# Order of the ALPHA rescale in the ScalarE half of the layer norm, and how the first conv input-projection units are grouped on TensorE

A Trainium2 kernel in raw Bass, reviewed for correctness before it was run.

## The reference

~~~python
import jax, jax.numpy as jnp
from jax import lax
import numpy as np
D_MODEL = 1024
BATCH = 1
SEQ = 256
DEPTH = 2
N_META = 16
N_MIXERS = 2
D_FF = 2816
CONV_WIDTH = 3
GLA_HEADS = 4
GLA_DK = D_MODEL // 2
GLA_DV = D_MODEL
GLA_HEAD_K = GLA_DK // GLA_HEADS
GLA_HEAD_V = GLA_DV // GLA_HEADS
GLA_GATE_RANK = 16
GLA_GATE_NORMALIZER = 16.0
GLA_CHUNK = 64
DEEPNORM_ALPHA = (2.0 * DEPTH) ** 0.25
DEEPNORM_BETA = (8.0 * DEPTH) ** -0.25
LN_EPS = 1e-5
RMS_EPS = 1e-6
N_CONV_LAYERS = (DEPTH + 1) // 2
N_GLA_LAYERS = DEPTH // 2
kernel_name = "hybrid_shortconv_gla_macaron_deepnorm"
def layer_norm(x, gain, bias):
    xf = x.astype(jnp.float32)
    mu = jnp.mean(xf, axis=-1, keepdims=True)
    var = jnp.mean(jnp.square(xf - mu), axis=-1, keepdims=True)
    y = (xf - mu) * lax.rsqrt(var + LN_EPS) * gain.astype(jnp.float32) + bias.astype(jnp.float32)
    return y.astype(x.dtype)
def swiglu_ffn(h, w_in, w_out):
    gate, up = jnp.split(h @ w_in, 2, axis=-1)
    return (jax.nn.silu(gate) * up) @ w_out
def short_conv_mixer(h, w_in, w_conv, w_out):
    bgate, cgate, u = jnp.split(h @ w_in, 3, axis=-1)
    u = cgate * u
    L = u.shape[1]
    up = jnp.pad(u, ((0, 0), (CONV_WIDTH - 1, 0), (0, 0)))
    conv = w_conv[0] * up[:, 0:L]
    for tap in range(1, CONV_WIDTH):
        conv = conv + w_conv[tap] * up[:, tap:tap + L]
    return (bgate * conv) @ w_out
def gla_mixer(h, w_in, w_gate_up, b_gate, norm_w, w_out):
    bsz, L, _ = h.shape
    f32 = jnp.float32
    splits = [GLA_DK, 2 * GLA_DK, 2 * GLA_DK + GLA_DV, 2 * GLA_DK + 2 * GLA_DV]
    q, k, v, g, gz = jnp.split(h @ w_in, splits, axis=-1)
    log_a = jax.nn.log_sigmoid((gz @ w_gate_up + b_gate).astype(f32)) / GLA_GATE_NORMALIZER
    q = q.astype(f32) * (GLA_HEAD_K ** -0.5)
    k = k.astype(f32)
    v = v.astype(f32)
    pad = (-L) % GLA_CHUNK
    padw = ((0, 0), (pad, 0), (0, 0))
    q, k, v, log_a = (jnp.pad(t, padw) for t in (q, k, v, log_a))
    Lp = L + pad
    nc = Lp // GLA_CHUNK
    def to_chunks(t, d):
        return t.reshape(bsz, nc, GLA_CHUNK, GLA_HEADS, d).transpose(1, 0, 3, 2, 4)
    q = to_chunks(q, GLA_HEAD_K)
    k = to_chunks(k, GLA_HEAD_K)
    v = to_chunks(v, GLA_HEAD_V)
    b = jnp.cumsum(to_chunks(log_a, GLA_HEAD_K), axis=3)
    b_ref = b[:, :, :, GLA_CHUNK // 2:GLA_CHUNK // 2 + 1, :]
    b_last = b[:, :, :, -1:, :]
    scores = jnp.einsum('nbhik,nbhjk->nbhij', q * jnp.exp(b - b_ref), k * jnp.exp(b_ref - b))
    causal = jnp.tril(jnp.ones((GLA_CHUNK, GLA_CHUNK), dtype=bool))
    scores = jnp.where(causal, scores, 0.0)
    o_intra = jnp.einsum('nbhij,nbhjv->nbhiv', scores, v)
    q_inter = q * jnp.exp(b)
    k_state = k * jnp.exp(b_last - b)
    decay = jnp.exp(b_last[:, :, :, 0, :])
    def step(state, xs):
        qi, ks, vi, dec = xs
        o = jnp.einsum('bhck,bhkv->bhcv', qi, state)
        state = dec[..., None] * state + jnp.einsum('bhck,bhcv->bhkv', ks, vi)
        return state, o
    s0 = jnp.zeros((bsz, GLA_HEADS, GLA_HEAD_K, GLA_HEAD_V), f32)
    _, o_inter = lax.scan(step, s0, (q_inter, k_state, v, decay))
    o = (o_intra + o_inter).transpose(1, 0, 3, 2, 4).reshape(bsz, Lp, GLA_HEADS, GLA_HEAD_V)[:, pad:]
    o = o * lax.rsqrt(jnp.mean(jnp.square(o), axis=-1, keepdims=True) + RMS_EPS) * norm_w.astype(f32)
    o = o.reshape(bsz, L, GLA_DV).astype(h.dtype) * jax.nn.silu(g)
    return o @ w_out
def setup_inputs(seed: int = 0) -> dict:
    key = jax.random.key(seed)
    ks = jax.random.split(key, 16)
    nrm = jax.random.normal
    D, F = D_MODEL, D_FF
    gla_in_width = 2 * GLA_DK + 2 * GLA_DV + GLA_GATE_RANK
    return {
        "x": nrm(ks[0], (BATCH, SEQ, D), jnp.float32),
        "meta_tokens": nrm(ks[1], (N_META, D), jnp.float32),
        "ln_gain": 1.0 + 0.02 * nrm(ks[2], (DEPTH, 3, D), jnp.float32),
        "ln_bias": 0.02 * nrm(ks[3], (DEPTH, 3, D), jnp.float32),
        "ffn_w_in": nrm(ks[4], (DEPTH, 2, D, 2 * F), jnp.float32) * D ** -0.5,
        "ffn_w_out": nrm(ks[5], (DEPTH, 2, F, D), jnp.float32) * (F ** -0.5 * DEEPNORM_BETA),
        "conv_w_in": nrm(ks[6], (N_CONV_LAYERS, D, 3 * D), jnp.float32) * D ** -0.5,
        "conv_w": nrm(ks[7], (N_CONV_LAYERS, CONV_WIDTH, D), jnp.float32) * CONV_WIDTH ** -0.5,
        "conv_w_out": nrm(ks[8], (N_CONV_LAYERS, D, D), jnp.float32) * (D ** -0.5 * DEEPNORM_BETA),
        "gla_w_in": nrm(ks[9], (N_GLA_LAYERS, D, gla_in_width), jnp.float32) * D ** -0.5,
        "gla_w_gate_up": nrm(ks[10], (N_GLA_LAYERS, GLA_GATE_RANK, GLA_DK), jnp.float32) * GLA_GATE_RANK ** -0.5,
        "gla_b_gate": 0.01 * nrm(ks[11], (N_GLA_LAYERS, GLA_DK), jnp.float32),
        "gla_norm_w": 1.0 + 0.02 * nrm(ks[12], (N_GLA_LAYERS, GLA_HEAD_V), jnp.float32),
        "gla_w_out": nrm(ks[13], (N_GLA_LAYERS, GLA_DV, D), jnp.float32) * (GLA_DV ** -0.5 * DEEPNORM_BETA),
    }
def reference(x, meta_tokens, ln_gain, ln_bias, ffn_w_in, ffn_w_out, conv_w_in, conv_w, conv_w_out,
              gla_w_in, gla_w_gate_up, gla_b_gate, gla_norm_w, gla_w_out):
    bsz = x.shape[0]
    meta = jnp.broadcast_to(meta_tokens[None].astype(x.dtype), (bsz, N_META, D_MODEL))
    h = jnp.concatenate([meta, x], axis=1)
    for i in range(DEPTH):
        h = layer_norm(DEEPNORM_ALPHA * h + 0.5 * swiglu_ffn(h, ffn_w_in[i, 0], ffn_w_out[i, 0]),
                       ln_gain[i, 0], ln_bias[i, 0])
        j = i // N_MIXERS
        if i % N_MIXERS == 0:
            mix = short_conv_mixer(h, conv_w_in[j], conv_w[j], conv_w_out[j])
        else:
            mix = gla_mixer(h, gla_w_in[j], gla_w_gate_up[j], gla_b_gate[j], gla_norm_w[j], gla_w_out[j])
        h = layer_norm(DEEPNORM_ALPHA * h + mix, ln_gain[i, 1], ln_bias[i, 1])
        h = layer_norm(DEEPNORM_ALPHA * h + 0.5 * swiglu_ffn(h, ffn_w_in[i, 1], ffn_w_out[i, 1]),
                       ln_gain[i, 2], ln_bias[i, 2])
    return h[:, N_META:]
_drawn_inputs = setup_inputs
def setup_inputs(seed=0):
    import zlib
    import numpy as np
    out = dict(_drawn_inputs(seed))
    spreads = {}
    factors = {'gla_b_gate': 8.0, 'gla_norm_w': 8.0}
    for name, (base, spread) in spreads.items():
        noise = np.random.default_rng([zlib.crc32(name.encode()), seed]).standard_normal(out[name].shape)
        drawn = base * np.exp(spread * noise) if base else spread * noise
        out[name] = __import__('jax').numpy.asarray(drawn.astype(out[name].dtype))
    for name, factor in factors.items():
        out[name] = (out[name] * factor).astype(out[name].dtype)
    return out
~~~

## The kernel before

This version passed the check below.

Parts that the change does not touch are left out, as marked.

~~~python
from contextlib import ExitStack
import concourse.bass as bass
from concourse import mybir
F32 = mybir.dt.float32
F32R = mybir.dt.float32r
ALU = mybir.AluOpType
ACT = mybir.ActivationFunctionType
P = 128
LN_EPS = 1e-5
RMS_EPS = 1e-6
RING = 6
KU = 8
WARM = (4, 4, 8)
def hybrid_trunk(nc, x, meta_tokens, ln_gain, ln_bias, ffn_w_in, ffn_w_out, conv_w_in, conv_w,
                 conv_w_out, gla_w_in, gla_w_gate_up, gla_b_gate, gla_norm_w, gla_w_out, out):
    _, SEQ, D = x.shape
    META = meta_tokens.shape[0]
    DEPTH = ln_gain.shape[0]
    F = ffn_w_out.shape[2]
    TAPS = conv_w.shape[1]
    RANK, DK = gla_w_gate_up.shape[1:]
    T = META + SEQ
    KD = D // P
    KF = F // P
    HEADS = DK // P
    VT = KD // HEADS
    HV = VT * P
    CH = 64
    NC = SEQ // CH
    KT0 = META + (NC - 1) * CH
    ALPHA = (2.0 * DEPTH) ** 0.25
    SETS = 3
    assert D == KU * P and META < CH // 2 and gla_norm_w.shape[1] == HV and DEPTH == 2
    FFN_IN, FFN_OUT = 2 * KF, 3 * KD
    K_PARTS = [(0, 8), (8, 16), (16, KF)]
    GLA_TILES = 1 + KD // 2 + KD // 2 + KD + KD
# ... lines 37 to 41 left out
    UNITS = at
    CONV_PARTS = (1, 2, 0)
    FFN_NORM = [0, 2, 3, 5]
    CONV_NORM, GLA_NORM = 1, 4
    LAST_NORM = 3 * DEPTH - 1
    ctx = ExitStack()
    with ctx:
        def sb(name, shape, dt=F32):
            return ctx.enter_context(nc.sbuf_tensor(name, shape, dt))
        def sem(name):
            return ctx.enter_context(nc.semaphore(name))
# ... lines 53 to 56 left out
        x_lo = sb("x_lo", [P, KD, T], F32R)
        resid = sb("resid", [P, KD, T])
        consts = sb("consts", [P, 6 * KD * 2 + TAPS * KD + VT])
        ident = sb("ident", [P, P])
# ... lines 61 to 75 left out
        scaled = sb("scaled", [P, 3, T])
        h_f = sb("h_f", [P, 3, T])
        silu_g = sb("silu_g", [P, SETS, T])
        prod = sb("prod", [P, SETS, T])
        with ExitStack() as inner:
            mid_hi = inner.enter_context(nc.sbuf_tensor("mid_hi", [P, KF, T], F32R))
            mid_lo = inner.enter_context(nc.sbuf_tensor("mid_lo", [P, KF, T], F32R))
        with ExitStack() as first:
            x_tok = first.enter_context(nc.sbuf_tensor("x_tok", [P, SEQ // P, D], F32))
            meta_tok = first.enter_context(nc.sbuf_tensor("meta_tok", [META, D], F32))
            const_rows = first.enter_context(nc.sbuf_tensor("const_rows", [P, P], F32))
        with ExitStack() as final:
            out_tok = final.enter_context(nc.sbuf_tensor("out_tok", [P, SEQ // P, D], F32))
        with ExitStack() as conv:
            cu = conv.enter_context(nc.sbuf_tensor("cu", [P, 2, TAPS - 1 + T], F32))
            u_sb = conv.enter_context(nc.sbuf_tensor("u_sb", [P, 2, T], F32))
            conv_t = conv.enter_context(nc.sbuf_tensor("conv_t", [P, 2, T], F32))
            yc_hi = conv.enter_context(nc.sbuf_tensor("yc_hi", [P, KD, T], F32R))
            yc_lo = conv.enter_context(nc.sbuf_tensor("yc_lo", [P, KD, T], F32R))
        gla = ctx.enter_context(ExitStack())
        def gb(name, shape, dt=F32):
            return gla.enter_context(nc.sbuf_tensor(name, shape, dt))
# ... lines 98 to 103 left out
        BLOCKS = 1 + NC // 2
# ... lines 105 to 108 left out
        silu_out = gate_area[:, 1, 0:KD * SEQ].rearrange("p (m t) -> p m t", m=KD)
        b_sb = h_f
        d_ref = scaled[:, :, 0:SEQ]
        d_last = gb("d_last", [P, 2, KT0])
# ... lines 113 to 127 left out
        bank = [ctx.enter_context(nc.psum_tensor(f"bank{i}", [P, 512], F32)) for i in range(8)]
# ... lines 129 to 134 left out
        x_turned, h0_ready = sem("x_turned"), sem("h0_ready")
        xhi_ready, xlo_ready, resid_ready, resid_late = sem("xhi_ready"), sem("xlo_ready"), sem("resid_ready"), sem("resid_late")
        silu_ready, prod_ready = sem("silu_ready"), sem("prod_ready")
        midhi_ready, mid_ready = sem("midhi_ready"), sem("mid_ready")
# ... lines 139 to 143 left out
        centred, var_ready, std_ready, rstd_ready = sem("centred"), sem("var_ready"), sem("std_ready"), sem("rstd_ready")
        scaled_ready, h_ready = sem("scaled_ready"), sem("h_ready")
        pad_zeroed, u_copied, conv_step, yc_ready = sem("pad_zeroed"), sem("u_copied"), sem("conv_step"), sem("yc_ready")
        gz_ones, gla_evac = sem("gz_ones"), sem("gla_evac")
# ... lines 148 to 160 left out
        RMS_BANKS = (6, 7, 4, 5)
        Y_CHUNKS = {21: (0, 1), 22: (2, 3), 23: (4, 5), 24: (6, 7)}
# ... lines 163 to 185 left out
        def _(sp):
# ... lines 187 to 215 left out
            for m in range(KD):
                for u, part in enumerate(CONV_PARTS):
                    load(n + 3 * m + u, w[:, :, part * D + m * P:part * D + (m + 1) * P])
            w = columns(conv_w_out[0])
            for m in range(KD):
# ... lines 221 to 232 left out
            load_ffn(3, unit0["f3"])
            for part in range(3):
                sp.wait_ge(out_copied, part + 1)
                b, cols = part % 2, slice(part // 2 * D // 2, (part // 2 + 1) * D // 2)
                sp.dma_start(out[0, b * P:(b + 1) * P, cols], out_tok[:, b, cols]).then_inc(out_stored, 16)
            sp.wait_ge(out_stored, 16 * 4)
        @block.gpsimd
        def _(pool):
# ... lines 241 to 274 left out
            def add_up(q, n_tok):
                cols = tokens(n_tok)
                def chunk(mo, step=0):
                    pool.wait_ge(z_ready, step * 2 + (KD * q + mo + 1))
                    if mo >= 2:
                        pool.wait_ge(total_ready, step * 2 + ((KD - 2) * q + mo - 1))
                    before = resid[:, 0:1, cols] if mo == 1 else total[:, cols]
                    nc.gpsimd.tensor_tensor(total[:, cols], before, resid[:, bass.ds(step * 2 + mo, 1), cols],
                                            ALU.add).then_inc(total_ready, 1)
                    pool.wait_ge(sq_ready, step * 2 + (KD * q + mo + 1))
# ... lines 285 to 293 left out
            def centre(q, n_tok):
                cols = tokens(n_tok)
                pool.wait_ge(mean_copied, q + 1)
                for k in range(1, KD):
                    nc.gpsimd.tensor_tensor(resid[:, k, cols], resid[:, k, cols], mean[:, cols],
                                            ALU.subtract).then_inc(centred, 1)
            def next_residual(q, n_tok):
                cols = tokens(n_tok)
                for k in range(KD // 2, KD):
                    pool.wait_ge(h_ready, KD * q + k + 1)
                    nc.gpsimd.tensor_scalar(resid[:, k, cols], h_f[:, k % 3, cols], ALPHA, None,
                                            ALU.mult).then_inc(resid_late, 1)
            for q in range(GLA_NORM):
# ... lines 307 to 311 left out
                pool.wait_ge(gla_evac, 1 + HEADS)
                if h >= 2:
                    pool.wait_ge(k_turned, h - 1)
                nc.gpsimd.tensor_tensor(k_st[:, h % 2, :], kT[:, h, 0:KT0], e_last[:], ALU.mult).then_inc(kst_ready, 1)
                pool.wait_ge(exps_ready, 5 * h + 4)
                pool.wait_ge(gla_evac, 1 + 2 * HEADS)
                nc.gpsimd.tensor_tensor(q_pos[:, h, :], qT[:, h, :], e_buf[:, 0, :], ALU.mult).then_inc(decayed, 1)
                pool.wait_ge(kst_ready, h + 1)
                nc.gpsimd.tensor_tensor(kT[:, h, META:T], kT[:, h, META:T], e_buf[:, 1, :], ALU.mult)
                pool.wait_ge(decayed, 2 * h + 1)
                nc.gpsimd.tensor_tensor(qT[:, h, :], qT[:, h, :], e_buf[:, 2, :], ALU.mult).then_inc(decayed, 1)
            def mask_scores(h):
                if h:
                    pool.wait_ge(scores_masked, 2 * h)
                pool.wait_ge(scores_copied, h + 1)
                s = sT[:, h % 2, :].rearrange("p (b i) -> p b i", i=P)
                nc.gpsimd.affine_select(out=s, in_=s, compare_op=ALU.is_ge, fill=0.0, base=0,
                                        pattern=[[0, NC // 2], [1, P]], channel_multiplier=-1).then_inc(scores_masked, 1)
                pool.wait_ge(scores_masked, 2 * h + 1)
                nc.gpsimd.memset(s[0:CH, :, CH:P], 0.0).then_inc(scores_masked, 1)
            def gate_output(m):
                pool.wait_ge(gla_evac, 2 + 2 * HEADS + KD + m)
                pool.wait_ge(o_scaled, m + 1)
                if m >= 2:
                    pool.wait_ge(y_ready, m - 1)
                nc.gpsimd.tensor_tensor(y_t[:, m % 2, :], o_sb[:, m, :], silu_out[:, m, :], ALU.mult).then_inc(y_step, 1)
            for h in range(HEADS):
                apply_decays(h)
                mask_scores(h)
            for m in range(KD):
                gate_output(m)
            add_up(GLA_NORM, SEQ)
            centre(GLA_NORM, SEQ)
            next_residual(GLA_NORM, SEQ)
            add_up(LAST_NORM, SEQ)
            centre(LAST_NORM, SEQ)
        @block.scalar
        def _(act):
            def split_hi(n, step=0):
                if n >= RING:
                    act.wait_ge(unit_used, n + 1 - RING + step * RING)
                act.wait_ge(raw_landed[n % RING], (step + (n // RING + 1)) * 16)
                nc.scalar.activation(w_hi[:, n % RING, :], raw[:, n % RING, :], ACT.Copy).then_inc(hi_split, 1)
            def square_chunk(q, mo, n_tok, step=0):
                cols = tokens(n_tok)
                if mo == 0:
                    act.wait_ge(shifted, q + 1)
                    nc.scalar.activation(total_sq[:, cols], resid[:, 0, cols], ACT.Square).then_inc(sq_ready, 1)
                    return
                act.wait_ge(z_ready, step * 2 + (KD * q + mo + 1))
                if mo >= 2:
                    act.wait_ge(totals_ready, step * 2 + ((KD - 2) * q + mo - 1))
                elif q:
                    act.wait_ge(stat_ready, 2 * q)
                nc.scalar.activation(sq[:, mo % 2, cols], resid[:, bass.ds(step * 2 + mo, 1), cols],
                                     ACT.Square).then_inc(sq_ready, 1)
            def normalise(q, n_tok, late):
                def split_hi_late(i):
                    if i < len(late):
                        split_hi(late[i] + RING)
                cols = tokens(n_tok)
                act.wait_ge(stat_ready, 2 * q + 1)
                nc.scalar.activation(mean_sq[:, cols], bank[4][:, 0:n_tok], ACT.Square).then_inc(meansq_ready, 1)
                nc.scalar.activation(mean[:, cols], bank[4][:, 0:n_tok], ACT.Copy).then_inc(mean_copied, 1)
                act.wait_ge(var_ready, q + 1)
                nc.scalar.activation(std[:, cols], var[:, cols], ACT.Sqrt, bias=eps[:, 0:1]).then_inc(std_ready, 1)
                for k in range(KD):
                    act.wait_ge(scaled_ready, KD * q + k + 1)
                    if q == LAST_NORM:
                        nc.scalar.activation(resid[:, k, cols], scaled[:, k % 3, cols], ACT.Identity,
                                             bias=ln_bias_col(q, k)).then_inc(h_ready, 1)
                        continue
                    nc.scalar.activation(x_hi[:, k, cols], scaled[:, k % 3, cols], ACT.Identity,
                                         bias=ln_bias_col(q, k)).then_inc(xhi_ready, 1)
                    if k >= 3:
                        act.wait_ge(xlo_ready, KD * (q + 1) + k - 2)
                    if k - 3 >= KD // 2:
                        act.wait_ge(resid_late, KD // 2 * q + (k - 2 - KD // 2))
                    nc.scalar.activation(h_f[:, k % 3, cols], scaled[:, k % 3, cols], ACT.Identity,
                                         bias=ln_bias_col(q, k)).then_inc(h_ready, 1)
                    if k < KD // 2:
                        act.wait_ge(h_ready, KD * q + k + 1)
                        nc.scalar.mul(resid[:, k, cols], h_f[:, k % 3, cols], ALPHA).then_inc(resid_ready, 1)
                    if k in (4, 6):
                        split_hi_late((k - 4) // 2)
                if q == LAST_NORM:
                    act.wait_ge(out_turned, 2)
                    nc.scalar.activation(out_tok[:, 1, D // 2:], bank[3][:], ACT.Copy).then_inc(last_copied, 1)
                    act.wait_ge(last_copied, 1)
                    act.dma_start(out[0, P:, D // 2:], out_tok[:, 1, D // 2:]).then_inc(out_stored, 16)
            def out_projection(q, n0, parts, n_tok):
                def chunk(mo, step=0):
                    n = n0 + parts * mo
                    if mo == KD - 1:
                        if parts == 3 and n + RING < UNITS:
                            split_hi(n + RING)
                        nc.scalar.activation(table_warm[:], eps[:, 0:1], ACT.Sqrt)
                        square_chunk(q, mo, n_tok)
                        normalise(q, n_tok, range(n + parts // 2, n + parts) if q != LAST_NORM else ())
                        return
                    for u in range(parts - 1):
                        if n + u + RING < UNITS:
                            split_hi(n + u + RING, step)
                    if n + parts - 1 + RING < UNITS:
                        split_hi(n + parts - 1 + RING, step)
                    if mo == 0:
                        act.wait_ge(z_ready, KD * q + 1)
                        nc.scalar.activation(z0_hi[:, tokens(n_tok)], resid[:, 0, tokens(n_tok)],
                                             ACT.Copy).then_inc(z0_rounded, 1)
                    if mo == 1:
                        square_chunk(q, 0, n_tok)
                    if mo >= 1:
                        square_chunk(q, mo, n_tok, step)
                if parts == 3:
                    chunk(0)
                    chunk(1)
                    with act.Fori(0, (KD - 4) // 2) as i:
                        chunk(2, i)
                        chunk(3, i)
                    chunk(KD - 2)
                    chunk(KD - 1)
                else:
                    for mo in range(KD):
                        chunk(mo)
            def ffn(f, n0, n_tok):
                cols = tokens(n_tok)
                def silu(t, step=0):
                    g = KF * f + t
                    act.wait_ge(unit_used, step * RING + (n0 + 2 * t + 1))
                    if g >= SETS:
                        act.wait_ge(mid_ready, step * SETS + (g - SETS + 1))
                    nc.scalar.activation(silu_g[:, t % SETS, cols], bank[2 * (t % SETS)][:, 0:n_tok],
                                         ACT.Silu).then_inc(silu_ready, 1)
                def tile(t, step=0):
                    n = n0 + 2 * t
                    split_hi(n + RING, step)
                    silu(t, step)
                    split_hi(n + 1 + RING, step)
                silu(0)
                split_hi(n0 + RING)
                silu(1)
                for u in range(1, 4):
                    split_hi(n0 + u + RING)
                for t in range(2, 2 + SETS):
                    tile(t)
                with act.Fori(0, (KF - 4) // SETS - 1) as i:
                    for t in range(2 + SETS, 2 + 2 * SETS):
                        tile(t, i)
                tile(KF - 2)
                tile(KF - 1)
                out_projection(FFN_NORM[f], n0 + FFN_IN, 3, n_tok)
            act.dma_start(meta_tok[:], meta_tokens).then_inc(meta_landed, 16)
            act.dma_start(x_tok[:, :, D // 2:], x[0].rearrange("(b p) d -> p b d", p=P)[:, :, D // 2:]).then_inc(x_landed[1], 16)
            split_hi(0)
            for k in range(KD):
                act.wait_ge(h0_ready, k + 1)
                nc.scalar.activation(x_hi[:, k, :], resid[:, k, :], ACT.Copy).then_inc(xhi_ready, 1)
                if k == 3:
                    split_hi(1)
            for n in range(2, RING):
                split_hi(n)
            act.wait_ge(consts_turned, 1)
            nc.scalar.activation(consts[:], bank[5][:, 0:consts.shape[1]], ACT.Copy).then_inc(consts_ready, 1)
            act.wait_ge(xlo_ready, KD)
            nc.scalar.mul(resid[:], resid[:], ALPHA).then_inc(alpha_applied, 1)
            act.wait_ge(consts_ready, 1)
            act.wait_ge(fills_done, 1)
# ... lines 479 to 501 left out
            def gla_tile(j):
# ... lines 503 to 508 left out
                elif j <= 2 * HEADS:
                    nc.scalar.mul(qT[:, j - 1 - HEADS, :], ps[:, 0:SEQ], float(P) ** -0.5).then_inc(gla_evac, 1)
                elif j <= 2 * HEADS + KD:
                    v = j - 1 - 2 * HEADS
# ... lines 513 to 558 left out
            def copy_o(h):
# ... lines 560 to 565 left out
                nc.scalar.activation(o_sq[:], o, ACT.Square).then_inc(o_squared, 1)
            def root_ms(part):
                heads = slice(0, 96) if part == 0 else slice(96, P)
                act.wait_ge(ms_made, 3 if part == 0 else 4)
                nc.scalar.activation(rms[heads, :], bank[2][heads, 0:SEQ], ACT.Sqrt,
                                     bias=eps[heads, 1:2]).then_inc(rms_root, 1)
# ... lines 572 to 603 left out
        def _(dve):
# ... lines 605 to 609 left out
            def take_shift(q, mo, n_tok, step=0):
                r = resid[:, bass.ds(step * 2 + mo, 1), tokens(n_tok)]
                nc.vector.tensor_tensor(r, r, shift[:, tokens(n_tok)], ALU.subtract).then_inc(shift_off, 1)
            def z_chunk(q, mo, n_tok, step=0):
                cols = tokens(n_tok)
                scale = 0.5 if q in FFN_NORM else 1.0
                z = resid[:, bass.ds(step * 2 + mo, 1), cols]
                if mo == 0:
                    if q == 0:
                        dve.wait_ge(alpha_applied, 1)
                    else:
                        dve.wait_ge(resid_ready, KD // 2 * q)
                        dve.wait_ge(resid_late, KD // 2 * q)
                if mo == 1:
                    dve.wait_ge(shift_meaned, q + 1)
                    nc.vector.tensor_copy(shift[:, cols], bank[4][:, 0:n_tok]).then_inc(shift_copied, 1)
                    dve.wait_ge(shift_copied, q + 1)
                    nc.vector.tensor_tensor(resid[:, 0:1, cols], resid[:, 0:1, cols], shift[:, cols],
                                            ALU.subtract).then_inc(shifted, 1)
                    take_shift(q, 1, n_tok)
# ... lines 630 to 635 left out
            def normalise(q, n_tok, late):
                cols = tokens(n_tok)
                def x_low(k):
                    dve.wait_ge(h_ready, KD * q + k + 1)
                    nc.vector.tensor_tensor(x_lo[:, k, cols], h_f[:, k % 3, cols], x_hi[:, k, cols].bitcast(F32),
                                            ALU.subtract).then_inc(xlo_ready, 1)
                dve.wait_ge(stat_ready, 2 * q + 2)
                dve.wait_ge(meansq_ready, q + 1)
                nc.vector.tensor_tensor(var[:, cols], bank[5][:, 0:n_tok], mean_sq[:, cols], ALU.subtract).then_inc(var_ready, 1)
                dve.wait_ge(mean_copied, q + 1)
                nc.vector.tensor_tensor(resid[:, 0, cols], resid[:, 0, cols], mean[:, cols],
                                        ALU.subtract).then_inc(first_centred, 1)
                dve.wait_ge(std_ready, q + 1)
                nc.vector.reciprocal(rstd[:, cols], std[:, cols]).then_inc(rstd_ready, 1)
                dve.wait_ge(rstd_ready, q + 1)
                for k in range(KD):
# ... lines 652 to 655 left out
                    if k >= 3:
                        dve.wait_ge(h_ready, KD * q + k - 2)
                    nc.vector.scalar_tensor_tensor(out=scaled[:, k % 3, cols], in0=resid[:, k, cols],
                                                   scalar=ln_gain_col(q, k), in1=rstd[:, cols], op0=ALU.mult,
                                                   op1=ALU.mult).then_inc(scaled_ready, 1)
                    if k >= 1 and q != LAST_NORM:
                        x_low(k - 1)
                if q == LAST_NORM:
                    for part in range(3):
                        dve.wait_ge(out_turned, part // 2 + 1)
                        nc.vector.tensor_copy(out_tok[:, part % 2, part // 2 * D // 2:(part // 2 + 1) * D // 2],
                                              bank[part][:]).then_inc(out_copied, 1)
                else:
                    x_low(KD - 1)
# ... lines 670 to 699 left out
            def ffn(f, n0, n_tok):
# ... lines 701 to 728 left out
                tile(KF - 1)
                out_projection(FFN_NORM[f], n0 + FFN_IN, 3, n_tok)
            nc.vector.memset(meanD[:], 1.0 / D)
            nc.vector.memset(meanV[:], 1.0 / HV)
# ... lines 733 to 738 left out
            def take_x(k):
                dve.wait_ge(x_turned, k + 1)
                nc.vector.tensor_copy(resid[:, k, :], bank[k][:, 0:T]).then_inc(h0_ready, 1)
            def first_x_low(k):
                dve.wait_ge(xhi_ready, k + 1)
                nc.vector.tensor_tensor(x_lo[:, k, :], resid[:, k, :], x_hi[:, k, :].bitcast(F32),
                                        ALU.subtract).then_inc(xlo_ready, 1)
            for k in range(4):
# ... lines 747 to 838 left out
            def states(h):
# ... lines 840 to 843 left out
                for c in range(NC):
# ... lines 845 to 849 left out
                    nc.vector.scalar_tensor_tensor(out=state[:, c, :], in0=state[:, c - 1, :],
                                                   scalar=decay[:, h, c:c + 1], in1=ps, op0=ALU.mult,
                                                   op1=ALU.add).then_inc(state_ready, 1)
            def invert_rms(part):
                heads = slice(0, 96) if part == 0 else slice(96, P)
                dve.wait_ge(rms_root, part + 1)
                nc.vector.reciprocal(rms[heads, :], rms[heads, :]).then_inc(rms_ready, 1)
            def scale_o(h):
# ... lines 858 to 896 left out
        def _(pe):
            def block_of(w, n, k):
                return w[:, n % RING, k * P:(k + 1) * P]
            def multiply(ps, n, source, cols, k0=0, k1=KU, first=True, last=True, step=0, ready=None):
# ... lines 901 to 909 left out
                mm.then_inc(unit_used, 1)
            def multiply_together(outs, n0, q):
                cols = tokens(outs[0].shape[-1])
                gen = q + 1
# ... lines 914 to 934 left out
            def statistics(q, n_tok):
                cols = tokens(n_tok)
                pe.wait_ge(z_ready, KD * (q + 1))
                nc.tensor.matmul(bank[4][:, 0:n_tok], meanD[:], resid[:, KD - 1, cols], start=False,
                                 stop=True).then_inc(stat_ready, 1)
                pe.wait_ge(sq_ready, KD * (q + 1))
# ... lines 941 to 952 left out
                    pe.wait_ge(total_ready, (KD - 2) * (q + 1))
                    nc.tensor.matmul(bank[4][:, 0:n_tok], meanD[:], total[:, cols], start=True, stop=False)
                    pe.wait_ge(totals_ready, (KD - 2) * (q + 1))
                    nc.tensor.matmul(bank[5][:, 0:n_tok], meanD[:], total_sq[:, cols], start=True, stop=False)
                def chunk(mo, step=0):
                    ps = bank[6 + mo % 2][:, 0:n_tok]
                    if mo >= 2:
                        pe.wait_ge(z_ready, step * 2 + (KD * q + mo - 1))
                    for u, (k0, k1) in enumerate(k_parts):
                        if mo == 1 and parts == 3 and u == 1:
                            mean_of_first()
                        if mo == KD - 1 and parts == 3 and u == 2:
                            statistics_before_last()
                        multiply(ps, n0 + parts * mo + u, source, src_cols, k0, k1, u == 0, u == parts - 1, step,
                                 ready if mo == 0 else None)
                    if mo == 1 and parts == 1:
                        mean_of_first()
                    if mo == KD - 1 and parts == 1:
                        statistics_before_last()
                if parts == 3:
                    chunk(0)
                    chunk(1)
                    with pe.Fori(0, (KD - 4) // 2) as i:
                        chunk(2, i)
                        chunk(3, i)
                    chunk(KD - 2)
                    chunk(KD - 1)
                else:
                    for mo in range(KD):
                        chunk(mo)
                statistics(q, n_tok)
            def ffn(f, n0, n_tok, q):
                cols = tokens(n_tok)
                def tile(t, step=0, ready=None):
                    g = KF * f + t
                    if t >= SETS:
                        pe.wait_ge(mid_ready, step * SETS + (g - SETS + 1))
                    for half in range(2):
                        multiply(bank[2 * (t % SETS) + half][:, 0:n_tok], n0 + 2 * t + half, (x_hi, x_lo), cols,
                                 step=step, ready=ready if half == 0 else None)
                if q is None:
                    tile(0, ready=(xlo_ready, 0))
                    turn_constants()
                    tile(1)
                else:
                    multiply_together([bank[b][:, 0:n_tok] for b in range(4)], n0, q)
                if q is None:
                    pe.wait_ge(consts_ready, 1)
                tile(2)
                tile(3)
                tile(4)
                with pe.Fori(0, (KF - 4) // SETS - 1) as i:
                    for t in range(5, 5 + SETS):
                        tile(t, i)
                tile(KF - 2)
                tile(KF - 1)
                out_projection(FFN_NORM[f], n0 + FFN_IN, K_PARTS, (mid_hi, mid_lo), (mid_ready, KF * f), n_tok)
            def turn_constants():
                n_rows = consts.shape[1]
                pe.wait_ge(rows_landed, 16 * 4)
                pe.wait_ge(xlo_ready, KD)
                nc.tensor.transpose(bank[5][:, 0:n_rows], const_rows[0:n_rows, :],
                                    ident[0:n_rows, 0:n_rows]).then_inc(consts_turned, 1)
            pe.wait_ge(masks_set, 1)
            pe.wait_ge(meta_landed, 16)
            for k in range(KD):
                if k == KD // 2:
                    pe.wait_ge(hi_split, 1)
                    keep_warm(0, 2, bank[KD - 1])
                if k % (KD // 2) == 0:
                    pe.wait_ge(x_landed[k // (KD // 2)], 16)
                chunk_cols = slice(k * P, (k + 1) * P)
                nc.tensor.transpose(bank[k][:, 0:META], meta_tok[:, chunk_cols], ident[0:META, 0:META])
                for b in range(SEQ // P):
                    mm = nc.tensor.transpose(bank[k][:, META + b * P:META + (b + 1) * P], x_tok[:, b, chunk_cols], ident[:])
                mm.then_inc(x_turned, 1)
            pe.wait_ge(fills_done, 1)
            ffn(0, unit0["f0"], T, None)
            n0 = unit0["conv"]
            every = slice(0, T)
            multiply_together([bank[b][:, 0:T] for b in range(3)], n0, FFN_NORM[0])
            def conv_chunk(m, step=0):
                if m >= 2:
                    pe.wait_ge(yc_ready, step * 2 + (m - 1))
                for part in range(3):
                    multiply(bank[3 * (m % 2) + part][:, 0:T], n0 + 3 * m + part, (x_hi, x_lo), every, step=step)
            conv_chunk(1)
            with pe.Fori(0, KD // 2 - 1) as i:
                conv_chunk(2, i)
                conv_chunk(3, i)
            out_projection(CONV_NORM, n0 + 3 * KD, [(0, KU)], (yc_hi, yc_lo), (yc_ready, 0), T)
            ffn(1, unit0["f1"], T, CONV_NORM)
            ffn(2, unit0["f2"], T, FFN_NORM[1])
            n0 = unit0["gla"]
            main = tokens(SEQ)
            def logits():
                pe.wait_ge(gla_evac, 1)
                pe.wait_ge(gate_landed, 32)
                for b in range(BLOCKS):
                    r = slice(0, META) if b == 0 else slice(META + (b - 1) * P, META + b * P)
                    nc.tensor.matmul(bank[4 + b][0:r.stop - r.start, :], gzT[:, r], gate_up[:], start=True,
                                     stop=True).then_inc(logits_made, 1)
            def cumulate(h):
                pe.wait_ge(log_a_ready, 2)
                pe.wait_ge(masks_set, 3)
                if h >= 2:
                    pe.wait_ge(b_copied, h - 1)
                for b in range(BLOCKS):
                    r = slice(0, META) if b == 0 else slice(META + (b - 1) * P, META + b * P)
                    size = r.stop - r.start
                    mm = nc.tensor.matmul(bank[6 + h % 2][:, r], log_a[0:size, b, h * P:(h + 1) * P],
                                          cum[0:size, 0:size], start=True, stop=True)
                mm.then_inc(cum_made, 1)
            def turn_v(v):
                pe.wait_ge(gla_evac, 2 + 2 * HEADS + v)
                if v >= 1:
                    pe.wait_ge(v_tok_ready, v)
                nc.tensor.transpose(bank[5][0:META, SEQ:SEQ + P], vT[:, v % 2, span(0)], ident[:])
                for b in range(SEQ // P):
                    mm = nc.tensor.transpose(bank[5][:, b * P:(b + 1) * P], vT[:, v % 2, META + b * P:META + (b + 1) * P], ident[:])
                mm.then_inc(v_turned, 1)
            def turn_k(h):
                pe.wait_ge(kst_ready, h + 1)
                if h >= 1:
                    pe.wait_ge(state_ready, NC * h)
                for b in range(BLOCKS):
                    r = slice(0, META) if b == 0 else slice(META + (b - 1) * P, min(META + b * P, KT0))
                    mm = nc.tensor.transpose(bank[4][0:r.stop - r.start, b * P:(b + 1) * P], k_st[:, h % 2, r], ident[:])
                mm.then_inc(k_turned, 1)
            def scores(h):
                pe.wait_ge(decayed, 2 * h + 2)
                for b in range(SEQ // P):
                    i = slice(b * P, (b + 1) * P)
                    mm = nc.tensor.matmul(bank[2][:, SEQ + b * P:SEQ + (b + 1) * P], kT[:, h, META + b * P:META + (b + 1) * P], q_pos[:, h, i],
                                          start=True, stop=True)
                mm.then_inc(scores_made, 1)
            def outers(h):
                pe.wait_ge(k_tok_ready, h + 1)
                pe.wait_ge(v_tok_ready, VT * (h + 1))
                if h >= 1:
                    pe.wait_ge(state_ready, NC * h)
                else:
                    pe.wait_ge(b_copied, HEADS)
                for c in range(NC):
                    mm = nc.tensor.matmul(outer_tile(c), k_tok[rows(c), h % 2, blk(c), :],
                                          v_tok[rows(c), h % 2, blk(c), :], start=True, stop=True)
                mm.then_inc(outer_made, 1)
            def outputs(h):
                pe.wait_ge(scores_masked, 2 * h + 2)
                pe.wait_ge(state_ready, NC * (h + 1))
                if h:
                    pe.wait_ge(o_copied, h)
                for vt in range(VT):
                    v_cols = slice(vt * P, (vt + 1) * P)
                    for b in range(SEQ // P):
                        first = vt * SEQ + b * P
                        nc.tensor.matmul(bank[3][:, first:first + P], v_tok[:, h % 2, 1 + b, v_cols],
                                         sT[:, h % 2, b * P:(b + 1) * P], start=True, stop=False)
                        for c in (2 * b + 1, 2 * b + 2):
                            ps = bank[3][:, vt * SEQ + (c - 1) * CH:vt * SEQ + c * CH]
                            mm = nc.tensor.matmul(ps, state[:, c - 1, v_cols], qT[:, h, body(c)], start=False,
                                                  stop=c == 2 * b + 2)
                mm.then_inc(o_made, 1)
            def mean_square(h):
                pe.wait_ge(o_squared, h + 1)
# ... lines 1118 to 1122 left out
            def spread_rms(h):
# ... lines 1124 to 1127 left out
                nc.tensor.matmul(bank[RMS_BANKS[h]][:, 0:SEQ], pick[rows32, :], rms[rows32, :], start=True,
                                 stop=True).then_inc(rms_spread, 1)
            multiply_together([bank[b][:, 0:T] for b in range(4)], n0, FFN_NORM[2])
            for j in range(4, GLA_TILES):
                pe.wait_ge(gla_evac, j - 3 if j < 6 else j - 1)
# ... lines 1133 to 1161 left out
            for k in range(KD):
                pe.wait_ge(h_ready, KD * LAST_NORM + k + 1)
                for b in range(SEQ // P):
                    mm = nc.tensor.transpose(bank[2 * (k // (KD // 2)) + b][:, (k % (KD // 2)) * P:(k % (KD // 2) + 1) * P],
                                             resid[:, k, META + b * P:META + (b + 1) * P], ident[:])
                if k % (KD // 2) == KD // 2 - 1:
                    mm.then_inc(out_turned, 1)
_INS = ["x", "meta_tokens", "ln_gain", "ln_bias", "ffn_w_in", "ffn_w_out", "conv_w_in", "conv_w", "conv_w_out",
        "gla_w_in", "gla_w_gate_up", "gla_b_gate", "gla_norm_w", "gla_w_out"]
_OUTS = [((1, 256, 1024), "float32")]
def kernel(**inputs):
# ... lines 1173 to 1178 left out
    for name in _INS:
        a = _np.ascontiguousarray(inputs[name])
        arrays[f"in_{name}_dram"] = a
        args.append(nc.dram_tensor(f"in_{name}_dram", a.shape, _mybir.dt.from_np(a.dtype), kind="ExternalInput").ap())
    for i, (shape, dtype) in enumerate(_OUTS):
        dt = _mybir.dt.from_np(_np.dtype(dtype))
        args.append(nc.dram_tensor(f"out_{i}_dram", shape, dt, kind="ExternalOutput").ap())
# ... lines 1186 to 1190 left out
~~~

## The change

The ScalarE part of `normalise` no longer waits for its own `h_f` write and rescales it in the same trip. It rescales the previous chunk one trip later, so the write latency is hidden behind `x_hi` and the next `h_f`. On TensorE, the projection that starts while the first norm is still producing chunks now covers four weight units instead of three, as the FFN and GLA entries already do. `conv_chunk(1)` then has only its remaining two parts to do.

~~~diff
--- before.py
+++ after.py
@@ -388,11 +388,11 @@
                     if k - 3 >= KD // 2:
                         act.wait_ge(resid_late, KD // 2 * q + (k - 2 - KD // 2))
                     nc.scalar.activation(h_f[:, k % 3, cols], scaled[:, k % 3, cols], ACT.Identity,
                                          bias=ln_bias_col(q, k)).then_inc(h_ready, 1)
-                    if k < KD // 2:
-                        act.wait_ge(h_ready, KD * q + k + 1)
-                        nc.scalar.mul(resid[:, k, cols], h_f[:, k % 3, cols], ALPHA).then_inc(resid_ready, 1)
+                    if 1 <= k <= KD // 2:
+                        act.wait_ge(h_ready, KD * q + k)
+                        nc.scalar.mul(resid[:, k - 1, cols], h_f[:, (k - 1) % 3, cols], ALPHA).then_inc(resid_ready, 1)
                     if k in (4, 6):
                         split_hi_late((k - 4) // 2)
                 if q == LAST_NORM:
                     act.wait_ge(out_turned, 2)
@@ -1029,13 +1029,13 @@
             pe.wait_ge(fills_done, 1)
             ffn(0, unit0["f0"], T, None)
             n0 = unit0["conv"]
             every = slice(0, T)
-            multiply_together([bank[b][:, 0:T] for b in range(3)], n0, FFN_NORM[0])
+            multiply_together([bank[b][:, 0:T] for b in range(4)], n0, FFN_NORM[0])
             def conv_chunk(m, step=0):
                 if m >= 2:
                     pe.wait_ge(yc_ready, step * 2 + (m - 1))
-                for part in range(3):
+                for part in range(1 if m == 1 else 0, 3):
                     multiply(bank[3 * (m % 2) + part][:, 0:T], n0 + 3 * m + part, (x_hi, x_lo), every, step=step)
             conv_chunk(1)
             with pe.Fori(0, KD // 2 - 1) as i:
                 conv_chunk(2, i)
~~~

## The check

The check is the build for the chip, then a run in the instruction-level simulator with its race detector on. The run must end, and the outputs must be finite and agree with the reference within bounds. The ways it can end:

A. it passes
B. a data race: two accesses to the same memory (SBUF, PSUM or DRAM) that nothing orders, a PSUM bank conflict among them
C. a semaphore race: a wait that different increments can meet, or an increment or clear that is not ordered with a wait and can change what the wait sees
D. deadlock or hang: instructions wait on each other for ever, whether the build finds the cycle, the simulator stops, or the run times out
E. NaN or inf turns up in an output or on the way
F. wrong values: finite, but they differ from the reference by more than the check allows
G. a read of memory that was never written or still holds another tile's data, or an access out of bounds
H. the build refuses the kernel: no space, an operand or instruction that the hardware rules do not allow, or a check of the builder such as low-precision accumulation
I. the chip stops the program with an error

## The review, before the run

**Delayed rescale, counts.** The old guard `k < KD // 2` ran for k = 0..3. The new `1 <= k <= KD // 2` runs for k = 1..4 on chunk k-1, again chunks 0..3. `resid_ready` still rises by 4 per norm, and `z_chunk` waits `dve.wait_ge(resid_ready, KD // 2 * q)`. Pool's `next_residual` still owns chunks 4..7. The last norm leaves by `continue` before this code.

**RAW on `h_f`.** Chunk k-1 is the (KD*q + k)-th increment of `h_ready`, and the new wait is `KD * q + k`. Only ScalarE increments that semaphore, in order. The wait is exact.

**WAR on `resid[:, k-1]`.** VectorE reads it when it makes `scaled` chunk k-1. ScalarE has already waited `scaled_ready` to `KD * q + k + 1`, which is stronger than before.

**WAR on the three `h_f` slots.** This is the place that deserves the least trust.
- Chunk k overwrites the slot of chunk k-3, whose rescale is now issued in trip k-2, after `h_f` chunk k-2.
- The `xlo_ready` wait proves only that `x_low(k-3)` is done.
- The `scaled_ready` wait reaches back through VectorE's `x_low(k-2)` to completion of `h_f` chunk k-2. The old rescale preceded that write and was covered; the new one follows it and is not.
- For k = 3, the read by `mul(0)` and the write of `h_f` chunk 3 are therefore ordered only by ScalarE program order. `h_f` 2, `mul(1)` and two `x_hi` writes lie between them.
- The Trainium skill's PSUM page calls the ScalarE queue strict FIFO. An older read followed by a younger write is safe in a streaming in-order pipe; the same-engine hazard measured on the VectorE page is read-after-write.
- The author does wait for similar write-after-read cases on Pool (`pool.wait_ge(kst_ready, h + 1)` before `kT` is rewritten). A detector that demands completion for every same-engine pair would object here.

**Later users of `h_f`.** `b_sb = h_f` is reused in GLA. The rescale of chunk 3 (slot 0) precedes `h_f` chunk 6 in the same slot on ScalarE, so waits on `h_ready` or `resid_late` still cover it.

**Deadlock in the norm.** VectorE's `scaled` and `x_low` wait on `h_ready`, never on `resid_ready`. The rescale waits on a ScalarE increment already issued. `split_hi_late` at k = 4 now comes right behind the rescale of chunk 3, which was ahead of it before too; at k = 6 its trip is unchanged.

**Four units together.** The outputs are banks 0..3 for units n0..n0+3. Unit n0+3 is m = 1, part 0, and `conv_chunk` would place it at `bank[3 * (1 % 2) + 0]`, bank 3. `range(1 if m == 1 else 0, 3)` then runs units n0+4 and n0+5 into banks 4 and 5. No unit is skipped or repeated, and the total of `unit_used` is unchanged. The trips with m = 2 and 3 still start at part 0.

**Bank 3 free.** Its last FFN use is the up half of tile 19 (19 % 3 = 1). The out projection waits on `mid_ready` through all 22 tiles before it ends. Norm statistics use banks 4 and 5, and z uses 6 and 7. In conv, `conv_chunk(3)` reuses bank 3 only after `yc_ready` reaches 2.

**Weights ready.** With U the first conv unit, n = U-3 in the last FFN output chunk. `split_hi(n + RING)` makes U+3 before `normalise`, and U+4 and U+5 follow as the late splits. Four units fit the ring of six. The VectorE low splits are not shown, but `multiply_together` over four banks already follows the same FFN code for GLA (`FFN_NORM[2]`) with the same parts and lateness.

**Numerics and shapes.** Products, column ranges and dtypes are the same. Each output has a bank to itself, so start flags do not disturb one another.

The remaining doubt is whether in-order ScalarE execution is accepted as ordering the `h_f` slot reuse. It is likely real ordering on the engine.

A 65%, B 24%, C 2%, D 4%, E 0.5%, F 2%, G 1%, H 1%, I 0.5%.

Forecast: A

## The result

The version failed with a data race.

~~~text
RaceCondition: Single-core race (core 0)
WRITE(h_f) without proper synchronization with prior op READ(h_f) which is Activation instruction #124, but this WRITE is only synchronized with Activation instructions through #123.
Prior Instruction I-1618 : ACT Activation wait:S[h_ready]>=1 out=[dt.float32@resid_set:[[2176, 128], [1, 272]]] in=[dt.float32@h_f_set:[[816, 128], [1, 272]], 0, 1.4142135623730951, 0] func=ActivationFunctionType.Identity  update:S[resid_ready]++1
Current Instruction I-1627 : ACT Activation wait:S[xlo_ready]>=9 out=[dt.float32@h_f_set:[[816, 128], [1, 272]]] in=[dt.float32@scaled_set:[[816, 128], [1, 272]], dt.float32@consts_set+51:[[122, 128], [1, 1]], 1, 0] func=ActivationFunctionType.Identity  update:S[h_ready]++1
~~~

## The repair

A later version passed the same check. Against the failing version:

~~~diff
--- before.py
+++ after.py
@@ -379,18 +379,20 @@
                     act.wait_ge(scaled_ready, KD * q + k + 1)
                     if q == LAST_NORM:
                         nc.scalar.activation(resid[:, k, cols], scaled[:, k % 3, cols], ACT.Identity,
                                              bias=ln_bias_col(q, k)).then_inc(h_ready, 1)
                         continue
                     nc.scalar.activation(x_hi[:, k, cols], scaled[:, k % 3, cols], ACT.Identity,
                                          bias=ln_bias_col(q, k)).then_inc(xhi_ready, 1)
                     if k >= 3:
                         act.wait_ge(xlo_ready, KD * (q + 1) + k - 2)
+                    if 0 <= k - 3 < KD // 2:
+                        act.wait_ge(resid_ready, KD // 2 * q + k - 2)
                     if k - 3 >= KD // 2:
                         act.wait_ge(resid_late, KD // 2 * q + (k - 2 - KD // 2))
                     nc.scalar.activation(h_f[:, k % 3, cols], scaled[:, k % 3, cols], ACT.Identity,
                                          bias=ln_bias_col(q, k)).then_inc(h_ready, 1)
                     if 1 <= k <= KD // 2:
                         act.wait_ge(h_ready, KD * q + k)
                         nc.scalar.mul(resid[:, k - 1, cols], h_f[:, (k - 1) % 3, cols], ALPHA).then_inc(resid_ready, 1)
                     if k in (4, 6):
                         split_hi_late((k - 4) // 2)
~~~

## Why

**The lines.** The failing version delays the ScalarE rescale by one trip: `nc.scalar.mul(resid[:, k - 1, cols], h_f[:, (k - 1) % 3, cols], ALPHA)`. It adds no guard to the later write that reuses the same `h_f` slot, `nc.scalar.activation(h_f[:, k % 3, cols], ...)`.

**Reading the message.**
- The prior instruction waits `S[h_ready]>=1`, scales by 1.414 and reads `h_f` at offset 0. With q = 0 the wait `KD * q + k` equals 1 at k = 1, so this is the rescale of chunk 0, issued in trip 1.
- The current instruction waits `S[xlo_ready]>=9`. `KD * (q + 1) + k - 2` is 9 at q = 0, k = 3. It writes chunk 3 into slot 3 % 3 = 0, the slot the rescale reads.

**What orders the two.** ScalarE issues, from trip 1 on: `x_hi` 1, `h_f` 1, rescale 0; `x_hi` 2, `h_f` 2, rescale 1; `x_hi` 3, `h_f` 3.
- The `xlo_ready` wait proves that `x_low(0)` finished, which needed only `h_ready` at 1.
- The `scaled_ready` wait of trip 3 needs `scaled` chunk 3. VectorE issues that after `x_low(1)`, which waited for `h_ready` at 2. This proves that ScalarE has finished `h_f` chunk 1.
- The next ScalarE instruction after `h_f` 1 is rescale 0. This fits "only synchronized with Activation instructions through #123", with the read as #124. Coverage falls short by exactly one instruction.

**Why the version before passed.** There the rescale of chunk 0 stood in trip 0, ahead of `h_f` 1. The same chain through `x_low(1)` covered it without any wait written for the purpose. Moving it behind `h_f` 1 put it just past the end of that chain.

The same count leaves the writes at k = 4, 5 and 6 one instruction short. At k = 4 the chain ends at `h_f` 2, and rescale 1 follows it. The run reports only the first pair, so the others come from the code and were not run.

**The repair.** These two lines remove the fault:

`if 0 <= k - 3 < KD // 2:` and `act.wait_ge(resid_ready, KD // 2 * q + k - 2)`

In the printed code `resid_ready` rises only with the rescales, four in each norm but the last, and in order. At k = 3, 4, 5 and 6 the wait asks for 4q + 1 to 4q + 4, the completions of rescales 0 to 3. Those are exactly the last ScalarE readers of the slots about to be written; the `xlo_ready` wait covers VectorE's read. Each was issued in trip k - 2, so the wait always looks back and cannot deadlock. At k = 7 the rescale is Pool's, and the existing `resid_late` wait covers it.

This cures the missing order: the write now waits for the read's completion and does not lean on issue order. The delayed rescale stays.

The rest of the repair hunk is context. The TensorE part, four units in `multiply_together` and `range(1 if m == 1 else 0, 3)`, has nothing to do with the fault. The repair leaves it in place, and the later version passed with it.

**Not settled.** The runs do not show whether the values would have been wrong in the failing version. The evidence shows missing ordering, not corrupted data.

## On a chip

Harm on a chip is not shown and seems unlikely for this pair. The Trainium skill's PSUM page states that the ScalarE queue is strict FIFO, and by the code four other activations stand between the read and the write. The same-engine stale-data hazard that the skill's VectorE page measures is read-after-write, so no shown source settles write-after-read on ScalarE.

## The review in hindsight

The review named the right pair and the right reach of the wait chain: "The old rescale preceded that write and was covered; the new one follows it and is not." It then forecast that the version passes, with 24% on the data race.

The step that misled the forecast is "An older read followed by a younger write is safe in a streaming in-order pipe". That argues about the engine, while the check is a race detector. The review noted that a detector may demand completion, and then leaned, without closing it by a line of code, on ScalarE program order being accepted.

The code pointed the other way. Pool waits on its own `kst_ready` before it rewrites `kT`, which the review quoted. It also waits on its own `decayed`, `pool.wait_ge(decayed, 2 * h + 1)`, before it rewrites the `qT` that it has just read. Both are same-engine write-after-read guards. With the old coverage shown to be lost and nothing put in its place, the suspicion was still open and should have decided the letter.

## What to carry to other kernels

When an instruction moves later in a rotating-buffer loop, recount how far each wait before the slot's next write reaches. Order that came only through another engine's chain can fall short by a single instruction. In this run the race detector did not accept program order on one engine as ordering a read before the overwrite of its slot. If the moved reader already increments a semaphore, check whether a wait on that count before the overwrite would name exactly this read, and which other readers of the slot still need their own wait.
